# Two-layer adaptively modulated transformer trunk with attention mixers and gated FFNs

A Trainium2 kernel in Tile, and a series of changes to it. Each change is traced through the code, then its result is given.

The kernel runs six sublayers, an FFN, an attention mixer and an FFN in each of two layers, over 256 tokens held as two tiles `h`. One list, `stream`, mixes weight units with modulation units ("col" and "gate"); `load_next` keeps four raw tiles loaded, and `pump` takes the units in order, half by half. A weight half becomes a high and a low F32R tile, at most 23 slots being live, and `mm3` multiplies with three TensorE matmuls. Gate units accumulate on VectorE in the single `gacc` tile, which `gate_bcast` reduces over partitions with a matmul by `ones` into the single `gbc` tile for `residual`. Tile inserts the waits, and `tc.manual_schedule()` keeps the order in which the code issues the work.

## The inputs

The reference program's inputs, by name, type and shape:

~~~text
x: float32 [1, 256, 1024]
c: float32 [1, 1024]
ada_w: float32 [2, 1024, 9216]
ada_b: float32 [2, 9216]
norm_g: float32 [2, 3, 1024]
ffn_wg: float32 [2, 2, 1024, 2816]
ffn_wu: float32 [2, 2, 1024, 2816]
ffn_wd: float32 [2, 2, 2816, 1024]
w_in: float32 [2, 1024, 2304]
qk_g: float32 [2, 2, 64]
lam_p: float32 [2, 4, 64]
subln_g: float32 [2, 128]
w_ba: float32 [2, 512, 1024]
w_bb: float32 [2, 512, 1024]
w_gate: float32 [2, 1024, 2048]
b_gate: float32 [2, 2048]
w_o: float32 [2, 1024, 1024]
final_g: float32 [1024]
~~~

## The kernel

This version passes the check below. Parts that the changes do not touch are left out, as marked.

~~~python
import math
import numpy as np
import concourse.bass as bass
from concourse import mybir
from concourse.masks import make_identity
F32 = mybir.dt.float32
F32R = mybir.dt.float32r
AF = mybir.ActivationFunctionType
ALU = mybir.AluOpType
AX = mybir.AxisListType
P = 128
D = 1024
S = 256
L = 2
F = 2816
NS = F // 256
NK = D // P
EPS = 1e-6
RAW_BUFS = 4
NSLOT = 23
RAW_BUFS = 4
NB2 = 12
TAIL = 3
def trunk(tc, a):
    nc = tc.nc
    with (
        tc.tile_pool(name="wp", bufs=1) as wp,
        tc.tile_pool(name="sb", bufs=1) as sb,
        tc.tile_pool(name="ps", bufs=1, space=bass.MemoryType.PSUM) as ps,
        tc.manual_schedule(),
    ):
        uid = [0]
        live = {"w": 0, "a": 0}
        cap_w = [NSLOT]
        def nm(s):
            uid[0] += 1
            return f"{s}_{uid[0]}"
        def gen(name="gen"):
            return ps.tile([P, 512], F32, tag="gen", bufs=4, name=nm(name))
        def accb(name="acc"):
            return ps.tile([P, 512], F32, tag="acc", bufs=4, name=nm(name))
        def b2(name, shape=(P, 512), dt=F32):
            return sb.tile(list(shape), dt, tag="b2", bufs=NB2, name=nm(name))
        def slot(name, shape, dt=F32, kind="a"):
            live[kind] += 1
            assert live["w"] + live["a"] <= NSLOT, (name, live)
            return wp.tile(list(shape), dt, tag="w4", bufs=NSLOT, name=nm(name))
        def free(n=1, kind="a"):
            live[kind] -= n
        def small(name, shape, bufs=6):
            return sb.tile(list(shape), F32, tag=f"sm{int(np.prod(shape[1:]))}", bufs=bufs, name=nm(name))
        def const(name, shape, dt=F32):
            return sb.tile(list(shape), dt, tag=name, bufs=1, name=name)
        def mm3(out, Lh, Ll, Rh, Rl, start, stop):
            nc.tensor.matmul(out, Lh, Rh, start=start, stop=False, skip_group_check=True)
            nc.tensor.matmul(out, Ll, Rh, start=False, stop=False, skip_group_check=True)
            nc.tensor.matmul(out, Lh, Rl, start=False, stop=stop, skip_group_check=True)
        cb = const("cb", [P, D])
        nc.sync.dma_start(cb, a["c"].broadcast_to([P, D]))
        h = [const(f"h{t}", [P, D]) for t in range(2)]
        for t in range(2):
            nc.sync.dma_start(h[t], a["x"][t * P:(t + 1) * P, :])
        ccol = const("ccol", [P, NK])
        abc = const("abc", [P, L, 3, 2, NK])
        ngc = const("ngc", [P, L, 3, NK])
        ident = const("ident", [P, P])
        make_identity(nc, ident)
        ones = const("ones", [P, P])
        nc.gpsimd.memset(ones, 1.0)
        mhalf = const("mhalf", [P, 8])
        nc.gpsimd.memset(mhalf, -0.5)
        def pow_half(out, in_):
            nc.gpsimd.tensor_tensor(out, in_, mhalf[:, 0:in_.shape[1]], op=ALU.pow)
        SUBS = [(l, s) for l in range(L) for s in range(3)]
        def cols(l, s):
            return [("col", l, s, w, u) for u in range(4) for w in (1, 0)]
        def gates(l, s):
            return [("gate", l, s, u) for u in range(4)]
        def weights(l, s):
            if s == 1:
                q = [("in", l, 0, 0), ("in", l, 0, 1), ("kv", l)]
                q += [("in", l, i, k) for i in (1, 2, 3) for k in range(2)]
                q += [("gt", l, j) for j in range(8)]
                q += [("wb", l, 0), ("wb", l, 1), ("wo", l, 0), ("wb", l, 2), ("wb", l, 3)]
                q += [("wo", l, j) for j in (1, 2, 3)]
                return q
            w = s // 2
            q = []
            for i in range(NS):
                q += [("gu", l, w, i, 0), ("gu", l, w, i, 1)]
                if i > 0:
                    q.append(("dn", l, w, i - 1))
            return q + [("dn", l, w, NS - 1)]
        ada_in = {
            (0, 0): gates(0, 0) + cols(0, 1),
            (0, 1): gates(0, 1) + cols(0, 2),
            (0, 2): gates(0, 2) + cols(1, 0) + gates(1, 0),
            (1, 0): cols(1, 1) + gates(1, 1),
            (1, 1): cols(1, 2),
            (1, 2): gates(1, 2),
        }
        stream = []
        for l, s in SUBS:
            w = weights(l, s)
            ad = list(ada_in[(l, s)])
            if (l, s) == (0, 0):
                c = cols(0, 0)
                g = [("gu", 0, 0, i, k) for k in range(2) for i in range(3)]
                stream += c[0:2] + g[0:2] + c[2:4] + g[2:3] + c[4:6] + g[3:5] + c[6:8] + g[5:6]
                w = [u for u in w if u not in g]
                lo, hi = 2, len(w) - 8
            elif s == 1:
                lo, hi = 3, len(w) - 4
            else:
                lo, hi = 3, len(w) - 8
            n = len(ad)
            put = 0
            for i, u in enumerate(w):
                stream.append(u)
                want = n if i >= hi else (0 if i < lo else (i - lo + 1) * n // (hi - lo))
                while put < want:
                    stream.append(ad[put])
                    put += 1
        SRC = {
            "in": lambda u: a["w_in5"][u[1], u[2], u[3]],
            "kv": lambda u: a["w_kv"][u[1]],
            "gt": lambda u: a["w_gate"][u[1], u[2]],
            "wb": lambda u: a["w_b"][u[1], u[2]],
            "wo": lambda u: a["w_o"][u[1], u[2]],
            "gu": lambda u: a["w_gu"][u[1], u[2], u[3], u[4]],
            "dn": lambda u: a["w_d"][u[1], u[2], u[3]],
            "col": lambda u: a["ada_t"][u[1], u[2], u[3], u[4]],
            "gate": lambda u: a["ada_g"][u[1], u[2], u[3]],
        }
        raws = {}
        nload = [0]
        def load_next():
            if nload[0] < len(stream):
                u = stream[nload[0]]
                nload[0] += 1
                raw = wp.tile([P, 2048], F32, tag="raw", bufs=RAW_BUFS, name=nm("raw"))
                nc.sync.dma_start(raw, SRC[u[0]](u))
                raws[u] = raw
        mods = {}
        def mod_of(l, s):
            if (l, s) not in mods:
                mods[(l, s)] = {
                    "raw": [sb.tile([P, NK], F32, tag=f"mraw{w}", bufs=3, name=nm("mraw")) for w in range(2)],
                    "a": sb.tile([P, NK], F32, tag="ma", bufs=3, name=nm("ma")),
                    "sh": sb.tile([P, NK], F32, tag="msh", bufs=3, name=nm("msh")),
                }
            return mods[(l, s)]
        def ada_col(u, r, i):
            _, l, s, which, uu = u
            m = mod_of(l, s)
            col = m["raw"][which]
            k = 2 * uu + i
            nc.vector.tensor_tensor_reduce(r, r, cb, 1.0, 0.0, op0=ALU.mult, op1=ALU.add, accum_out=col[:, k:k + 1])
            if i == 1:
                k = slice(2 * uu, 2 * uu + 2)
                if which == 0:
                    nc.vector.tensor_tensor(m["sh"][:, k], col[:, k], abc[:, l, s, 0, k], op=ALU.add)
                else:
                    tmp = small("sc1", (P, 2))
                    nc.vector.tensor_tensor(tmp, col[:, k], abc[:, l, s, 1, k], op=ALU.add)
                    nc.vector.scalar_tensor_tensor(m["a"][:, k], tmp, 1.0, ngc[:, l, s, k], op0=ALU.add, op1=ALU.mult)
        def ada_gate(u, r, i):
            _, l, s, uu = u
            m = mod_of(l, s)
            if uu == 0 and i == 0:
                if owed:
                    gate_bcast(*owed[0])
                owed.append((l, s))
                m["gacc"] = sb.tile([P, D], F32, tag="gacc", bufs=1, name=nm("gacc"))
                nc.gpsimd.memset(m["gacc"], 0.0)
                nc.scalar.dma_start(m["gacc"][0:1, :], a["ada_b_row"][l, s:s + 1, :])
            acc = m["gacc"]
            k = 2 * uu + i
            nc.vector.scalar_tensor_tensor(acc, r, ccol[:, k:k + 1], acc, op0=ALU.mult, op1=ALU.add)
        owed = []
        def gate_bcast(l, s):
            m = mods[(l, s)]
            if (l, s) not in owed:
                return
            owed.remove((l, s))
            m["g"] = sb.tile([P, D], F32, tag="gbc", bufs=1, name=nm("gbc"))
            for hf in range(2):
                bank = gen("gb")
                nc.tensor.matmul(bank, ones, m["gacc"][:, hf * 512:(hf + 1) * 512], start=True, stop=True)
                nc.scalar.mul(m["g"][:, hf * 512:(hf + 1) * 512], bank, 0.5)
        halves = {}
        pos = [0, 0]
        def pump(n=1):
            while n > 0 and pos[0] < len(stream):
                u = stream[pos[0]]
                isw = u[0] not in ("col", "gate")
                if isw and live["w"] + 2 > min(cap_w[0], NSLOT - live["a"]):
                    return False
                i = pos[1]
                r = raws[u][:, i * 1024:(i + 1) * 1024]
                if isw:
                    hi = slot("whi", (P, 1024), F32R, "w")
                    lo = slot("wlo", (P, 1024), F32R, "w")
                    nc.scalar.copy(hi, r)
                    nc.vector.tensor_tensor(lo, r, hi.bitcast(F32), op=ALU.subtract)
                    halves[u + (i,)] = (hi, lo)
                elif u[0] == "col":
                    ada_col(u, r, i)
                else:
                    ada_gate(u, r, i)
                n -= 1
                if i == 1:
                    pos[0] += 1
                    pos[1] = 0
                    del raws[u]
                    load_next()
                else:
                    pos[1] = 1
            return True
        def half(u, i):
            while u + (i,) not in halves:
                assert pump(1), (u, live)
            return halves[u + (i,)]
        def done(u, i, n=2):
            del halves[u + (i,)]
            free(2, "w")
            pump(n)
        class Norm:
            def __init__(self, t):
                self.t = t
                self.ssq = small("ssq", (P, 2))
            def square(self, hf):
                junk = b2("sq")
                nc.scalar.activation(junk, h[self.t][:, hf * 512:(hf + 1) * 512], AF.Square, scale=1.0 / 32.0,
                                     accum_out=self.ssq[:, hf:hf + 1])
            def stats(self):
                ms = small("ms", (P, 1))
                nc.vector.tensor_scalar(ms, self.ssq[:, 0:1], self.ssq[:, 1:2], EPS, op0=ALU.add, op1=ALU.add)
                self.rstd = small("rstd", (P, 1))
                pow_half(self.rstd, ms)
            def scale(self):
                self.xs = []
                for hf in range(2):
                    xs = b2("xs")
                    nc.vector.tensor_scalar(xs, h[self.t][:, hf * 512:(hf + 1) * 512], self.rstd[:, 0:1], None, op0=ALU.mult)
                    self.xs.append(xs)
            def transposes(self):
                self.banks = []
                for hf in range(2):
                    bank = gen("nt")
                    for i in range(4):
                        nc.tensor.transpose(bank[:, i * P:(i + 1) * P], self.xs[hf][:, i * P:(i + 1) * P], ident)
                    self.banks.append(bank)
            def modulate(self, l, s, nT):
                m = mods[(l, s)]
                nh, nl = nT
                tok = slice(self.t * P, (self.t + 1) * P)
                for hf in range(2):
                    bank = self.banks[hf]
                    for i in range(4):
                        k = hf * 4 + i
                        nc.scalar.activation(nh[:, k, tok], bank[:, i * P:(i + 1) * P], AF.Identity,
                                             bias=m["sh"][:, k:k + 1], scale=m["a"][:, k:k + 1])
                for hf in range(2):
                    bank = self.banks[hf]
                    nf = b2("nf")
                    for i in range(4):
                        k = hf * 4 + i
                        nc.vector.tensor_scalar(nf[:, i * P:(i + 1) * P], bank[:, i * P:(i + 1) * P],
                                                m["a"][:, k:k + 1], m["sh"][:, k:k + 1], op0=ALU.mult, op1=ALU.add)
                    kk = slice(hf * 4, hf * 4 + 4)
                    nc.vector.tensor_tensor(nl[:, kk, tok], nf.rearrange("p (k x) -> p k x", k=4),
                                            nh[:, kk, tok].bitcast(F32), op=ALU.subtract)
        def new_nT():
            return (sb.tile([P, NK, S], F32R, tag="nh", bufs=1, name=nm("nh")),
                    sb.tile([P, NK, S], F32R, tag="nl", bufs=1, name=nm("nl")))
        def residual(l, s, t, hf, acc):
            g = mods[(l, s)]["g"]
            x = slice(hf * 512, (hf + 1) * 512)
            tmp = b2("res")
            nc.vector.tensor_tensor(tmp, acc, g[:, x], op=ALU.mult)
            nc.vector.tensor_tensor(h[t][:, x], h[t][:, x], tmp, op=ALU.add)
        def boundary(i, acc, order0, order1, nT_next):
            l, s = SUBS[i]
            n = [Norm(0), Norm(1)]
            def run(t, order):
                for emit, hf in order:
                    emit()
                    if hf is not None:
                        residual(l, s, t, hf, acc[t][hf])
                        n[t].square(hf)
            run(0, order0)
            n[0].stats()
            n[0].scale()
            pump(1)
            cut = next(j for j, o in enumerate(order1) if o[1] is not None) + 1
            run(1, order1[:cut])
            if nT_next is not None:
                n[0].transposes()
                n[0].modulate(*SUBS[i + 1], nT_next)
            else:
                finish(n[0])
            run(1, order1[cut:])
            n[1].stats()
            n[1].scale()
            pump(2)
            if nT_next is None:
                finish(n[1])
            return n[1]
        def new_hT():
            return (sb.tile([P, 2, S], F32R, tag="hh", bufs=3, name=nm("hh")),
                    sb.tile([P, 2, S], F32R, tag="hl", bufs=3, name=nm("hl")))
        def tok_mm(bank, ncol, unit_of, nT, t, last):
            nh, nl = nT
            tok = slice(t * P, (t + 1) * P)
            for k in range(NK):
                u, i, c = unit_of(k)
                wh, wl = half(u, i)
                mm3(bank, nh[:, k, tok], nl[:, k, tok], wh[:, c:c + ncol], wl[:, c:c + ncol], k == 0, k == NK - 1)
                if last and (k == NK - 1 or unit_of(k + 1)[0:2] != (u, i)):
                    done(u, i, 0)
                if k in ((2, 5, 7) if ncol == 512 else (7,)):
                    pump(1)
        def gate_up_mm(g, u, unit, nT, ks, drop=True):
            nh, nl = nT
            for k in ks:
                un, i = unit(k)
                wh, wl = half(un, i)
                for c in range(2):
                    for j, bank in ((0, g), (1, u)):
                        w = slice((k % 2) * 512 + j * 256 + c * P, (k % 2) * 512 + j * 256 + (c + 1) * P)
                        mm3(bank[:, c * 256:(c + 1) * 256], wh[:, w], wl[:, w], nh[:, k, :], nl[:, k, :],
                            k == 0 and c == 0, k == NK - 1)
                if k % 2 == 1:
                    done(un, i)
        def gate_up_act(g, u):
            hh, hl = new_hT()
            sg = b2("sg")
            nc.scalar.activation(sg, g, AF.Silu)
            nc.vector.tensor_tensor(sg, u, sg, op=ALU.mult)
            sv = sg.rearrange("p (c x) -> p c x", c=2)
            nc.scalar.copy(hh, sv)
            nc.vector.tensor_tensor(hl, sv, hh.bitcast(F32), op=ALU.subtract)
            return hh, hl
        def ffn(i, nT, norm1, first, nT_next):
            l, s = SUBS[i]
            w = s // 2
            acc = []
            hT = {}
            consts = None
            def down_mm(idx, t, hf, last):
                u = ("dn", l, w, idx)
                wh, wl = half(u, hf)
                hh, hl = hT[idx]
                tok = slice(t * P, (t + 1) * P)
                for c in range(2):
                    x = slice(c * 512, (c + 1) * 512)
                    mm3(acc[t][hf], hh[:, c, tok], hl[:, c, tok], wh[:, x], wl[:, x],
                        idx == 0 and c == 0, idx == NS - 1 and c == 1)
                if last is not None:
                    done(u, hf, last)
            def down(idx):
                if not acc:
                    acc.extend([[accb("dn") for _ in range(2)] for _ in range(2)])
                for hf in range(2):
                    down_mm(idx, 0, hf, None)
                    down_mm(idx, 1, hf, 2)
            if first is not None:
                for idx, x in enumerate(first()):
                    hT[idx] = x
                start = 3
                down(0)
                down(1)
            else:
                start = 1
                hts = []
                for t in range(2):
                    bank = accb("gu")
                    tok_mm(bank, 512, lambda k: (("gu", l, w, 0, k // 4), (k // 2) % 2, (k % 2) * 512), nT, t, t == 1)
                    if t == 0:
                        norm1.transposes()
                        norm1.modulate(l, s, nT)
                    sg = b2("sg", (P, 256))
                    nc.scalar.activation(sg, bank[:, 0:256], AF.Silu)
                    ht = b2("ht", (P, 256))
                    nc.vector.tensor_tensor(ht, bank[:, 256:512], sg, op=ALU.mult)
                    hts.append(ht)
            def unit(idx):
                return lambda k: (("gu", l, w, idx, k // 4), (k // 2) % 2)
            for idx in range(start, NS):
                g, u = gen("g"), gen("u")
                gate_up_mm(g, u, unit(idx), nT, range(4))
                if idx == 1:
                    tb = gen("tb")
                    for t in range(2):
                        for c in range(2):
                            nc.tensor.transpose(tb[:, c * 256 + t * P:c * 256 + (t + 1) * P], hts[t][:, c * P:(c + 1) * P], ident)
                    tv = tb.rearrange("p (c x) -> p c x", c=2)
                    hh, hl = new_hT()
                    nc.scalar.copy(hh, tv)
                    nc.vector.tensor_tensor(hl, tv, hh.bitcast(F32), op=ALU.subtract)
                    hT[0] = (hh, hl)
                gate_up_mm(g, u, unit(idx), nT, range(4, NK))
                hT[idx] = gate_up_act(g, u)
                if idx - 1 < NS - TAIL:
                    down(idx - 1)
                if idx == 4 and s == 0:
                    consts = mixer_loads(l)
                if idx == 7:
                    gate_bcast(l, s)
                    if s == 0:
                        consts = mixer_consts(l, consts)
            T = list(range(NS - TAIL, NS))
            o0 = [(lambda hf=hf: down_mm(T[0], 0, hf, None), None) for hf in range(2)]
            for hf in range(2):
                for j in T[1:]:
                    o0.append((lambda j=j, hf=hf: down_mm(j, 0, hf, None), hf if j == T[-1] else None))
            o1 = []
            for hf in range(2):
                for j in T:
                    o1.append((lambda j=j, hf=hf: down_mm(j, 1, hf, 0), hf if j == T[-1] else None))
            return boundary(i, acc, o0, o1, nT_next), consts
        mc = {}
        def mixer_loads(l):
            if not mc:
                for name in ("cos", "sin"):
                    mc[name] = const(name, [P, 2, 64])
                    nc.scalar.dma_start(mc[name], a[name])
                mc["dist"] = const("dist", [P, 2, S])
                nc.scalar.dma_start(mc["dist"], a["dist"])
            g = sb.tile([P, 2, 64], F32, tag="qkg", bufs=1, name=nm("qkg"))
            nc.scalar.dma_start(g.rearrange("p a b -> p (a b)"), a["qk_g"][l:l + 1, :].broadcast_to([P, P]))
            lp = sb.tile([P, 256], F32, tag="lp", bufs=1, name=nm("lp"))
            nc.scalar.dma_start(lp, a["lam_p"][l:l + 1, :].broadcast_to([P, 256]))
            bg = sb.tile([P, 16], F32, tag="bg", bufs=1, name=nm("bg"))
            nc.scalar.dma_start(bg, a["b_gate_col"][l])
            sg = sb.tile([P, 1], F32, tag="subg", bufs=1, name=nm("subg"))
            nc.scalar.dma_start(sg, a["subln_col"][l])
            return g, lp, bg, sg
        def mixer_consts(l, loaded):
            g, lp, bg, sg = loaded
            cos, sin = mc["cos"], mc["sin"]
            lam_init = 0.8 - 0.6 * float(np.exp(-0.3 * l))
            C, Sn = [], []
            for w in range(2):
                ct = sb.tile([P, 2, 64], F32, tag=f"ropec{w}", bufs=1, name=nm("ropec"))
                st = sb.tile([P, 2, 64], F32, tag=f"ropes{w}", bufs=1, name=nm("ropes"))
                for t in range(2):
                    nc.vector.tensor_tensor(ct[:, t, :], cos[:, t, :], g[:, w, :], op=ALU.mult)
                    gv = g[:, w, :].rearrange("p (s f i) -> p s f i", s=2, f=2)
                    sv = sin[:, t, :].rearrange("p (s f i) -> p s f i", s=2, f=2)
                    ov = st[:, t, :].rearrange("p (s f i) -> p s f i", s=2, f=2)
                    for f in range(2):
                        nc.vector.tensor_tensor(ov[:, :, f, :], sv[:, :, f, :], gv[:, :, 1 - f, :], op=ALU.mult)
                C.append(ct)
                Sn.append(st)
            lv = lp.rearrange("p (a b d) -> p a b d", a=2, b=2)
            pr = b2("lpr", (P, 2, 64))
            nc.vector.tensor_tensor(pr, lv[:, :, 0, :], lv[:, :, 1, :], op=ALU.mult)
            ls = small("ls", (P, 2))
            nc.vector.tensor_reduce(ls, pr, axis=AX.X, op=ALU.add)
            nc.vector.tensor_scalar(bg, bg, 0.5, None, op0=ALU.mult)
            nc.vector.tensor_scalar(sg, sg, 1.0 - lam_init, None, op0=ALU.mult)
            def lam():
                le = small("le", (P, 2))
                nc.scalar.activation(le, ls, AF.Exp)
                nlam = sb.tile([P, 1], F32, tag="nlam", bufs=1, name=nm("nlam"))
                lt = small("lt", (P, 1))
                nc.vector.tensor_tensor(lt, le[:, 0:1], le[:, 1:2], op=ALU.subtract)
                nc.vector.tensor_scalar(nlam, lt, lam_init, -1.0, op0=ALU.add, op1=ALU.mult)
                return nlam
            return C, Sn, bg, sg, lam
        def mixer(i, nT, norm1, consts, nT_next):
            l = SUBS[i][0]
            nh, nl = nT
            dist = mc["dist"]
            C, Sn, bg, subg, lam = consts
            cap_w[0] = 12
            def proj(name, t):
                idx = {"qa": 0, "qd": 1, "kd": 2, "vd": 3}[name]
                bank = accb("pj")
                tok_mm(bank, 512, lambda k: (("in", l, idx, k // 4), (k // 2) % 2, (k % 2) * 512), nT, t, t == 1)
                return bank
            def proj_kv(t):
                bank = gen("kv")
                tok_mm(bank[:, 0:256], 256, lambda k: (("kv", l), k // 4, (k % 4) * 256), nT, t, t == 1)
                return bank
            def head_rstd(src, nheads):
                n = nheads * 64
                sq = b2("hsq", (P, n))
                nc.scalar.activation(sq, src, AF.Square, scale=0.125)
                ms = small("hms", (P, nheads))
                nc.vector.tensor_reduce(ms, sq.rearrange("p (h d) -> p h d", d=64), axis=AX.X, op=ALU.add)
                nc.vector.tensor_scalar(ms, ms, EPS, None, op0=ALU.add)
                r = small("hr", (P, nheads))
                pow_half(r, ms)
                return r
            def rope(src, nheads, w, t):
                n = nheads * 64
                sv = src.rearrange("p (h s f i) -> p h s f i", s=2, f=2, i=16)
                ct = C[w][:, t, :].rearrange("p (h d) -> p h d", h=1).broadcast_to([P, nheads, 64])
                st = Sn[w][:, t, :].rearrange("p (h s f i) -> p h s f i", h=1, s=2, f=2)
                q1 = b2("q1", (P, n))
# ... lines 504 to 507 left out
                for f in range(2):
                    nc.vector.tensor_tensor(q2v[:, :, :, f, :], sv[:, :, :, 1 - f, :],
                                            st[:, :, :, f, :].broadcast_to([P, nheads, 2, 16]), op=ALU.mult)
                return q1, q2
            def to_T(src, dst, t, n):
                bank = gen("tt")
                for i in range(n):
                    nc.tensor.transpose(bank[:, i * P:(i + 1) * P], src[:, i * P:(i + 1) * P], ident)
                nc.scalar.copy(dst[:, 0:n, t * P:(t + 1) * P], bank[:, 0:n * P].rearrange("p (k x) -> p k x", k=n))
            st = {"qsc": {}, "qr": {}, "kr": {}}
            kaT = sb.tile([P, 1, S], F32, tag="kaT", bufs=1, name=nm("kaT"))
            va = sb.tile([P, 2, P], F32, tag="va", bufs=1, name=nm("va"))
            def post_q(t, bank):
                r = head_rstd(bank, 8)
                q1, q2 = rope(bank, 8, 0, t)
                qr = b2("qr")
                nc.vector.tensor_tensor(qr.rearrange("p (j v d) -> p v j d", v=2, d=64),
                                        q1.rearrange("p (v j d) -> p v j d", v=2, d=64),
                                        q2.rearrange("p (v j d) -> p v j d", v=2, d=64), op=ALU.add)
                sc = sb.tile([P, 2, 4], F32, tag="qsc", bufs=2, name=nm("qsc"))
                nc.vector.tensor_scalar(sc, r.rearrange("p (v j) -> p v j", v=2), 0.125, None, op0=ALU.mult)
                st["qsc"][t], st["qr"][t] = sc, qr
            def post_kv(t, bank):
                r = head_rstd(bank[:, 0:P], 2)
                q1, q2 = rope(bank[:, 0:P], 2, 1, t)
                nc.vector.tensor_tensor(q1, q1, q2, op=ALU.add)
                nc.scalar.copy(va[:, t, :], bank[:, P:256])
                kr = b2("kr", (P, P))
                for v in range(2):
                    nc.vector.tensor_scalar(kr[:, v * 64:(v + 1) * 64], q1[:, v * 64:(v + 1) * 64], r[:, v:v + 1], None, op0=ALU.mult)
                st["kr"][t] = kr
# ... lines 539 to 561 left out
            def a_norm(jj, t):
                for v in range(2):
                    p = probs[jj, v, t]
                    rs = small("rs", (P, 2))
                    nc.vector.reciprocal(rs, sums[jj, v, t])
                    for i in range(2):
                        x = slice(i * 256, (i + 1) * 256)
                        nc.vector.tensor_scalar(p[:, x], p[:, x], rs[:, i:i + 1], None, op0=ALU.mult)
            pTs = {}
            def a_T(jj, i):
                for v in range(2):
                    bank = gen("pt")
                    for t in range(2):
                        for c in range(2):
                            nc.tensor.transpose(bank[:, c * 256 + t * P:c * 256 + (t + 1) * P],
                                                probs[jj, v, t][:, i * 256 + c * P:i * 256 + (c + 1) * P], ident)
                    pT = b2("pT")
                    nc.scalar.copy(pT, bank)
                    pTs[i, v] = pT
# ... lines 581 to 595 left out
            def qk_copy(bank):
                src = b2("qk")
                nc.scalar.copy(src, bank)
                return src
# ... lines 600 to 624 left out
            def b_norm(hd):
                for t in range(2):
                    x, sm = xs[hd, t]
                    rs = small("rs", (P, 2))
                    nc.vector.reciprocal(rs, sm)
                    c1 = small("c1", (P, 1))
                    nc.vector.tensor_tensor(c1, rs[:, 1:2], st["nlam"], op=ALU.mult)
                    nc.vector.tensor_scalar(x[:, 256:512], x[:, 256:512], c1[:, 0:1], None, op0=ALU.mult)
                    nc.vector.scalar_tensor_tensor(x[:, 0:256], x[:, 0:256], rs[:, 0:1], x[:, 256:512], op0=ALU.mult, op1=ALU.add)
            def b_T(hd):
                bank = gen("wt")
                for t in range(2):
                    for c in range(2):
                        nc.tensor.transpose(bank[:, c * 256 + t * P:c * 256 + (t + 1) * P], xs[hd, t][0][:, c * P:(c + 1) * P], ident)
                if hd % 2 == 0:
                    wTs["pair"] = slot("wT", (P, 2, 2, S))
                wTs[hd] = wTs["pair"][:, hd % 2]
                nc.scalar.copy(wTs[hd], bank.rearrange("p (c x) -> p c x", c=2))
# ... lines 643 to 678 left out
            def gate_mm(j, hf):
                if hf == 0:
                    gbank[j] = accb("gt")
                bank = gbank[j]
                for k in range(hf * 4, hf * 4 + 4):
                    wh, wl = half(("gt", l, j), hf)
                    for b in range(2):
                        w = slice((k % 4) * 256 + b * P, (k % 4) * 256 + (b + 1) * P)
                        mm3(bank[:, b * 256:(b + 1) * 256], wh[:, w], wl[:, w], nh[:, k, :], nl[:, k, :],
                            k == 0 and b == 0, k == NK - 1)
                done(("gt", l, j), hf, 1 + hf)
                if hf == 1:
                    if j % 2 == 0:
                        gts["pair"] = slot("gt", (P, 2, 2, S))
                    gt = gts["pair"][:, j % 2]
                    for b in range(2):
                        nc.scalar.activation(gt[:, b, :], bank[:, b * 256:(b + 1) * 256], AF.Tanh,
                                             bias=bg[:, b * 8 + j:b * 8 + j + 1], scale=0.5)
                    gts[j] = gt
            qa = [proj("qa", 0), None]
            norm1.transposes()
            norm1.modulate(l, 1, nT)
            kv = [proj_kv(0), None]
            st["nlam"] = lam()
# ... lines 703 to 782 left out
            def merge(jj):
# ... lines 784 to 794 left out
                for j2 in range(2):
# ... lines 796 to 800 left out
                    nc.vector.tensor_tensor(m[:, j2, 1, :], mv[:, 0, :], m[:, j2, 0, :].bitcast(F32), op=ALU.subtract)
                    ms_.append(m[:, j2])
                free(1)
            acc = []
            def wo(u, t, hf, last):
                if not acc:
                    acc.extend([[accb("wo") for _ in range(2)] for _ in range(2)])
                un = ("wo", l, u)
                tok = slice(t * P, (t + 1) * P)
                wh, wl = half(un, hf)
                for i in range(2):
                    k = u * 2 + i
                    x = slice(i * 512, (i + 1) * 512)
                    mm3(acc[t][hf], ms_[k][:, 0, tok], ms_[k][:, 1, tok], wh[:, x], wl[:, x], k == 0, k == 7)
                if last is not None:
                    done(un, hf, last)
            merge(0)
            merge(1)
            cap_w[0] = NSLOT
            for hf in range(2):
                wo(0, 0, hf, None)
# ... lines 822 to 824 left out
            free(4)
            o0 = [(lambda hf=hf: wo(1, 0, hf, None), None) for hf in range(2)]
            for hf in range(2):
                for u in (2, 3):
                    o0.append((lambda u=u, hf=hf: wo(u, 0, hf, None), hf if u == 3 else None))
            o1 = []
            for hf in range(2):
                for u in (1, 2, 3):
                    o1.append((lambda u=u, hf=hf: wo(u, 1, hf, 0), hf if u == 3 else None))
            n1 = boundary(i, acc, o0, o1, nT_next)
            free(4)
            return n1
        fin = {}
        def finish(n):
            if "g" not in fin:
                fin["g"] = sb.tile([P, D], F32, tag="gacc", bufs=1, name=nm("fgb"))
                nc.scalar.dma_start(fin["g"], a["final_g"].broadcast_to([P, D]))
            for hf in range(2):
                x = slice(hf * 512, (hf + 1) * 512)
                y = b2("y")
                nc.vector.tensor_tensor(y, n.xs[hf], fin["g"][:, x], op=ALU.mult)
                nc.sync.dma_start(a["out"][n.t * P:(n.t + 1) * P, x], y)
        def first(nT):
            nh, nl = nT
            banks = [[accb("g0"), accb("u0")] for _ in range(2)] + [[gen("g0"), gen("u0")]]
            def mod_k(u):
                pump(4)
                m = mods[(0, 0)]
                nf = b2("nf", (P, 2, S))
                for i in range(2):
                    k = 2 * u + i
                    src = xsT[k // 4][:, k % 4, :]
                    nc.scalar.activation(nh[:, k, :], src, AF.Identity, bias=m["sh"][:, k:k + 1], scale=m["a"][:, k:k + 1])
                    nc.vector.tensor_scalar(nf[:, i, :], src, m["a"][:, k:k + 1], m["sh"][:, k:k + 1], op0=ALU.mult, op1=ALU.add)
                kk = slice(2 * u, 2 * u + 2)
                nc.vector.tensor_tensor(nl[:, kk, :], nf, nh[:, kk, :].bitcast(F32), op=ALU.subtract)
            def go(sl, u):
                g, ub = banks[sl]
                for k in (2 * u, 2 * u + 1):
                    un, i = ("gu", 0, 0, sl, k // 4), (k // 2) % 2
                    wh, wl = half(un, i)
                    for c in range(2):
                        for j, bank in ((0, g), (1, ub)):
                            w = slice((k % 2) * 512 + j * 256 + c * P, (k % 2) * 512 + j * 256 + (c + 1) * P)
                            mm3(bank[:, c * 256:(c + 1) * 256], wh[:, w], wl[:, w], nh[:, k, :], nl[:, k, :],
                                k == 0 and c == 0, k == NK - 1)
                done(un, i, 0)
            mod_k(0)
            pump(4)
            go(0, 0)
            go(1, 0)
            mod_k(1)
            go(0, 1)
            go(1, 1)
            pump(2)
            go(2, 0)
            go(2, 1)
            mod_k(2)
            free(1)
            pump(4)
            go(0, 2)
            go(1, 2)
            mod_k(3)
            free(1)
            go(0, 3)
            hTs = [gate_up_act(*banks[0])]
            go(1, 3)
            hTs.append(gate_up_act(*banks[1]))
            pump(2)
            go(2, 2)
            go(2, 3)
            hTs.append(gate_up_act(*banks[2]))
            pump(4)
            return hTs
        for _ in range(RAW_BUFS):
            load_next()
        nc.scalar.dma_start(ccol, a["c_col"])
        nc.scalar.dma_start(abc, a["ada_b_col"])
        nc.scalar.dma_start(ngc, a["norm_g_col"])
        nc.scalar.activation(cb, cb, AF.Silu)
        nT = new_nT()
        xsT = [slot("xsT", (P, 4, S)) for _ in range(2)]
        for t in range(2):
            n = Norm(t)
            n.square(0)
            n.square(1)
            n.stats()
            n.scale()
            n.transposes()
            for hf in range(2):
                nc.scalar.copy(xsT[hf][:, :, t * P:(t + 1) * P], n.banks[hf].rearrange("p (k x) -> p k x", k=4))
        nc.scalar.activation(ccol, ccol, AF.Silu)
        norm1 = None
        consts = None
        for i, (l, s) in enumerate(SUBS):
            nxt = new_nT() if i + 1 < len(SUBS) else None
            if s == 1:
                norm1 = mixer(i, nT, norm1, consts, nxt)
            else:
                norm1, consts = ffn(i, nT, norm1, (lambda nT=nT: first(nT)) if i == 0 else None, nxt)
            nT = nxt
def _tables():
    pos = np.arange(S)
    row = (pos // 64 - (S // 64) // 2).astype(np.float32)
    col = (pos % 64 - 32).astype(np.float32)
    e = np.arange(0, 32, 2, dtype=np.float32) / np.float32(32)
    inv = (np.float32(1.0) / np.power(np.float32(10000.0), e, dtype=np.float32)).astype(np.float32)
    ar = (row[:, None] * inv).astype(np.float32).astype(np.float64)
    ac = (col[:, None] * inv).astype(np.float32).astype(np.float64)
    cos = np.concatenate([np.cos(ar), np.cos(ar), np.cos(ac), np.cos(ac)], 1).astype(np.float32)
    sin = np.concatenate([-np.sin(ar), np.sin(ar), -np.sin(ac), np.sin(ac)], 1).astype(np.float32)
    dist = np.abs(pos[:, None] - pos[None, :]).astype(np.float32)
    def tiles(v):
        return np.ascontiguousarray(v.reshape(2, P, -1).transpose(1, 0, 2))
    return {"cos": tiles(cos), "sin": tiles(sin), "dist": tiles(dist)}
def _layout(x, c, ada_w, ada_b, norm_g, ffn_wg, ffn_wu, ffn_wd, w_in, qk_g, lam_p, subln_g, w_ba, w_bb, w_gate, b_gate,
            w_o, final_g):
    o = {}
    def put(name, v):
        o[name] = np.ascontiguousarray(v)
    put("x", x[0])
    put("c", c)
    put("c_col", c.reshape(NK, P).T)
    ab = ada_b.reshape(L, 3, 3, D)
    put("ada_b_col", ab[:, :, 0:2].reshape(L, 3, 2, NK, P).transpose(4, 0, 1, 2, 3))
    put("ada_b_row", ab[:, :, 2])
    put("norm_g_col", norm_g.reshape(L, 3, NK, P).transpose(3, 0, 1, 2))
    aw = ada_w.reshape(L, D, 3, 3, D)
    put("ada_t", aw[:, :, :, 0:2].reshape(L, D, 3, 2, 4, 2, P).transpose(0, 2, 3, 4, 6, 5, 1).reshape(L, 3, 2, 4, P, 2048))
# ... lines 954 to 972 left out
def kernel(**inputs):
# ... lines 974 to 979 left out
    for name, v in data.items():
        arrays[f"in_{name}_dram"] = v
        aps[name] = nc.dram_tensor(f"in_{name}_dram", v.shape, mybir.dt.from_np(v.dtype), kind="ExternalInput").ap()
    aps["out"] = nc.dram_tensor("out_0_dram", (S, D), F32, kind="ExternalOutput").ap()
# ... lines 984 to 988 left out
~~~

## The check

Each version is built for the chip and then run in the instruction-level simulator with its race detector on. The run must end, and the outputs must be finite and agree with the reference within bounds. A version can fail by a data race (a PSUM bank conflict among them), a semaphore race, a deadlock, NaN or inf, wrong values, a read of memory that it has not written, or a refusal by the build. The simulator fills memory that was never written with NaN and refuses most reads of bytes that still belong to an earlier tile. Tile gives a tile its slot at its first write; tiles of one tag take their slots in the order in which the code first writes them, while other ready work may be reordered; a deadlock over slots is found when the kernel is built.

## Change 1, to the kernel above

This one passes the check and is taken as given; some later changes start from it.

~~~diff
--- before.py
+++ after.py
@@ -173,7 +173,7 @@
                 owed.append((l, s))
                 m["gacc"] = sb.tile([P, D], F32, tag="gacc", bufs=1, name=nm("gacc"))
                 nc.gpsimd.memset(m["gacc"], 0.0)
-                nc.scalar.dma_start(m["gacc"][0:1, :], a["ada_b_row"][l, s:s + 1, :])
+                nc.sync.dma_start(m["gacc"][0:1, :], a["ada_b_row"][l, s:s + 1, :])
             acc = m["gacc"]
             k = 2 * uu + i
             nc.vector.scalar_tensor_tensor(acc, r, ccol[:, k:k + 1], acc, op0=ALU.mult, op1=ALU.add)
@@ -319,7 +319,7 @@
                 mm3(bank, nh[:, k, tok], nl[:, k, tok], wh[:, c:c + ncol], wl[:, c:c + ncol], k == 0, k == NK - 1)
                 if last and (k == NK - 1 or unit_of(k + 1)[0:2] != (u, i)):
                     done(u, i, 0)
-                if k in ((2, 5, 7) if ncol == 512 else (7,)):
+                if ncol * (k + 1) % 2048 == 0:
                     pump(1)
         def gate_up_mm(g, u, unit, nT, ks, drop=True):
             nh, nl = nT
@@ -404,12 +404,10 @@
                 hT[idx] = gate_up_act(g, u)
                 if idx - 1 < NS - TAIL:
                     down(idx - 1)
-                if idx == 4 and s == 0:
-                    consts = mixer_loads(l)
-                if idx == 7:
+                if idx == 6:
                     gate_bcast(l, s)
                     if s == 0:
-                        consts = mixer_consts(l, consts)
+                        consts = mixer_consts(l)
             T = list(range(NS - TAIL, NS))
             o0 = [(lambda hf=hf: down_mm(T[0], 0, hf, None), None) for hf in range(2)]
             for hf in range(2):
@@ -421,25 +419,22 @@
                     o1.append((lambda j=j, hf=hf: down_mm(j, 1, hf, 0), hf if j == T[-1] else None))
             return boundary(i, acc, o0, o1, nT_next), consts
         mc = {}
-        def mixer_loads(l):
+        def mixer_consts(l):
             if not mc:
                 for name in ("cos", "sin"):
                     mc[name] = const(name, [P, 2, 64])
-                    nc.scalar.dma_start(mc[name], a[name])
+                    nc.sync.dma_start(mc[name], a[name])
                 mc["dist"] = const("dist", [P, 2, S])
-                nc.scalar.dma_start(mc["dist"], a["dist"])
+                nc.sync.dma_start(mc["dist"], a["dist"])
+            cos, sin = mc["cos"], mc["sin"]
             g = sb.tile([P, 2, 64], F32, tag="qkg", bufs=1, name=nm("qkg"))
-            nc.scalar.dma_start(g.rearrange("p a b -> p (a b)"), a["qk_g"][l:l + 1, :].broadcast_to([P, P]))
+            nc.sync.dma_start(g.rearrange("p a b -> p (a b)"), a["qk_g"][l:l + 1, :].broadcast_to([P, P]))
             lp = sb.tile([P, 256], F32, tag="lp", bufs=1, name=nm("lp"))
-            nc.scalar.dma_start(lp, a["lam_p"][l:l + 1, :].broadcast_to([P, 256]))
+            nc.sync.dma_start(lp, a["lam_p"][l:l + 1, :].broadcast_to([P, 256]))
             bg = sb.tile([P, 16], F32, tag="bg", bufs=1, name=nm("bg"))
-            nc.scalar.dma_start(bg, a["b_gate_col"][l])
+            nc.sync.dma_start(bg, a["b_gate_col"][l])
             sg = sb.tile([P, 1], F32, tag="subg", bufs=1, name=nm("subg"))
-            nc.scalar.dma_start(sg, a["subln_col"][l])
-            return g, lp, bg, sg
-        def mixer_consts(l, loaded):
-            g, lp, bg, sg = loaded
-            cos, sin = mc["cos"], mc["sin"]
+            nc.sync.dma_start(sg, a["subln_col"][l])
             lam_init = 0.8 - 0.6 * float(np.exp(-0.3 * l))
             C, Sn = [], []
             for w in range(2):
@@ -686,7 +681,7 @@
                         w = slice((k % 4) * 256 + b * P, (k % 4) * 256 + (b + 1) * P)
                         mm3(bank[:, b * 256:(b + 1) * 256], wh[:, w], wl[:, w], nh[:, k, :], nl[:, k, :],
                             k == 0 and b == 0, k == NK - 1)
-                done(("gt", l, j), hf, 1 + hf)
+                done(("gt", l, j), hf, 1)
                 if hf == 1:
                     if j % 2 == 0:
                         gts["pair"] = slot("gt", (P, 2, 2, S))
@@ -838,7 +833,7 @@
         def finish(n):
             if "g" not in fin:
                 fin["g"] = sb.tile([P, D], F32, tag="gacc", bufs=1, name=nm("fgb"))
-                nc.scalar.dma_start(fin["g"], a["final_g"].broadcast_to([P, D]))
+                nc.sync.dma_start(fin["g"], a["final_g"].broadcast_to([P, D]))
             for hf in range(2):
                 x = slice(hf * 512, (hf + 1) * 512)
                 y = b2("y")
@@ -898,9 +893,9 @@
             return hTs
         for _ in range(RAW_BUFS):
             load_next()
-        nc.scalar.dma_start(ccol, a["c_col"])
-        nc.scalar.dma_start(abc, a["ada_b_col"])
-        nc.scalar.dma_start(ngc, a["norm_g_col"])
+        nc.sync.dma_start(ccol, a["c_col"])
+        nc.sync.dma_start(abc, a["ada_b_col"])
+        nc.sync.dma_start(ngc, a["norm_g_col"])
         nc.scalar.activation(cb, cb, AF.Silu)
         nT = new_nT()
         xsT = [slot("xsT", (P, 4, S)) for _ in range(2)]
~~~

## Change 2, on top of change 1

~~~diff
--- before.py
+++ after.py
@@ -92,11 +92,11 @@
                     q.append(("dn", l, w, i - 1))
             return q + [("dn", l, w, NS - 1)]
         ada_in = {
-            (0, 0): gates(0, 0) + cols(0, 1),
-            (0, 1): gates(0, 1) + cols(0, 2),
+            (0, 0): gates(0, 0) + cols(0, 1) + gates(0, 1),
+            (0, 1): cols(0, 2),
             (0, 2): gates(0, 2) + cols(1, 0) + gates(1, 0),
-            (1, 0): cols(1, 1) + gates(1, 1),
-            (1, 1): cols(1, 2),
+            (1, 0): cols(1, 1) + gates(1, 1) + cols(1, 2)[:4],
+            (1, 1): cols(1, 2)[4:],
             (1, 2): gates(1, 2),
         }
         stream = []
@@ -110,7 +110,7 @@
                 w = [u for u in w if u not in g]
                 lo, hi = 2, len(w) - 8
             elif s == 1:
-                lo, hi = 3, len(w) - 4
+                lo, hi = 6, len(w) - 8
             else:
                 lo, hi = 3, len(w) - 8
             n = len(ad)
@@ -168,21 +168,14 @@
             _, l, s, uu = u
             m = mod_of(l, s)
             if uu == 0 and i == 0:
-                if owed:
-                    gate_bcast(*owed[0])
-                owed.append((l, s))
                 m["gacc"] = sb.tile([P, D], F32, tag="gacc", bufs=1, name=nm("gacc"))
                 nc.gpsimd.memset(m["gacc"], 0.0)
                 nc.sync.dma_start(m["gacc"][0:1, :], a["ada_b_row"][l, s:s + 1, :])
             acc = m["gacc"]
             k = 2 * uu + i
             nc.vector.scalar_tensor_tensor(acc, r, ccol[:, k:k + 1], acc, op0=ALU.mult, op1=ALU.add)
-        owed = []
         def gate_bcast(l, s):
             m = mods[(l, s)]
-            if (l, s) not in owed:
-                return
-            owed.remove((l, s))
             m["g"] = sb.tile([P, D], F32, tag="gbc", bufs=1, name=nm("gbc"))
             for hf in range(2):
                 bank = gen("gb")
@@ -300,6 +293,7 @@
                 n[0].modulate(*SUBS[i + 1], nT_next)
             else:
                 finish(n[0])
+            pump(1)
             run(1, order1[cut:])
             n[1].stats()
             n[1].scale()
@@ -318,9 +312,7 @@
                 wh, wl = half(u, i)
                 mm3(bank, nh[:, k, tok], nl[:, k, tok], wh[:, c:c + ncol], wl[:, c:c + ncol], k == 0, k == NK - 1)
                 if last and (k == NK - 1 or unit_of(k + 1)[0:2] != (u, i)):
-                    done(u, i, 0)
-                if ncol * (k + 1) % 2048 == 0:
-                    pump(1)
+                    done(u, i)
         def gate_up_mm(g, u, unit, nT, ks, drop=True):
             nh, nl = nT
             for k in ks:
@@ -347,7 +339,6 @@
             w = s // 2
             acc = []
             hT = {}
-            consts = None
             def down_mm(idx, t, hf, last):
                 u = ("dn", l, w, idx)
                 wh, wl = half(u, hf)
@@ -404,10 +395,8 @@
                 hT[idx] = gate_up_act(g, u)
                 if idx - 1 < NS - TAIL:
                     down(idx - 1)
-                if idx == 6:
+                if idx == (6 if l == 0 else 4):
                     gate_bcast(l, s)
-                    if s == 0:
-                        consts = mixer_consts(l)
             T = list(range(NS - TAIL, NS))
             o0 = [(lambda hf=hf: down_mm(T[0], 0, hf, None), None) for hf in range(2)]
             for hf in range(2):
@@ -417,7 +406,7 @@
             for hf in range(2):
                 for j in T:
                     o1.append((lambda j=j, hf=hf: down_mm(j, 1, hf, 0), hf if j == T[-1] else None))
-            return boundary(i, acc, o0, o1, nT_next), consts
+            return boundary(i, acc, o0, o1, nT_next)
         mc = {}
         def mixer_consts(l):
             if not mc:
@@ -681,7 +670,7 @@
                         w = slice((k % 4) * 256 + b * P, (k % 4) * 256 + (b + 1) * P)
                         mm3(bank[:, b * 256:(b + 1) * 256], wh[:, w], wl[:, w], nh[:, k, :], nl[:, k, :],
                             k == 0 and b == 0, k == NK - 1)
-                done(("gt", l, j), hf, 1)
+                done(("gt", l, j), hf)
                 if hf == 1:
                     if j % 2 == 0:
                         gts["pair"] = slot("gt", (P, 2, 2, S))
@@ -916,7 +905,11 @@
             if s == 1:
                 norm1 = mixer(i, nT, norm1, consts, nxt)
             else:
-                norm1, consts = ffn(i, nT, norm1, (lambda nT=nT: first(nT)) if i == 0 else None, nxt)
+                norm1 = ffn(i, nT, norm1, (lambda nT=nT: first(nT)) if i == 0 else None, nxt)
+                if s == 0:
+                    pass
+            if i + 1 < len(SUBS) and SUBS[i + 1][1] == 1:
+                consts = mixer_consts(SUBS[i + 1][0])
             nT = nxt
 def _tables():
     pos = np.arange(S)
~~~

The change moves some gate and column units to earlier sublayers, removes the `owed` bookkeeping, changes pumping, broadcasts at `idx == 4` in layer 1, and builds mixer constants after `ffn`. Two things are to be checked: whether each `gate_bcast` reads the single-buffered `gacc` before the next gate's `memset` is issued, and whether all `gates(1, 2)` units are accumulated when `gate_bcast(1, 2)` runs.

In `(0, 2)` `want` is `(i-2)*16//22` and reaches 13 at weight 20, `("gu", 0, 1, 7, 0)`, where `gates(1, 0)` start. From weight 2 to there stand 19 weight and 12 modulation units, 62 halves. The four `done(u, i)` of `tok_mm` pump 8, `idx` 1 to 4 pump 12 each, and `gate_up_mm` of `idx` 5 pumps 8: 64. A full pool, 11 halves ahead, gets there too. The new `memset` is thus issued before `gate_up_act` of `idx` 5.

It needs the one `gacc` slot, held until `gate_bcast(0, 2)` at `idx == 6`. Its `scalar_tensor_tensor` waits on VectorE, which `tc.manual_schedule()` keeps in code order, so `hl` of `idx` 5 stays behind it. `down(5)` needs `hl`, and TensorE has `down(5)` before the broadcast's matmuls. The circle is closed over one slot.

A second fault is `gate_bcast(1, 2)` at `idx == 4`: its units follow weights 8, 13, 19 and 24, so at most two are in `gacc`. The build stops at the deadlock before any value exists.

Verdict: it deadlocks.

Result: the version deadlocked.

~~~text
DeadlockException: Deadlock detected!
Tile gacc_912_5134 (needed by I-5135, InstMemset from kernel.py::172) is waiting for a slot of tag 'gacc' of pool 'sb' (bufs=1); all of that tag's slots are held by gacc_780_4290.
If the tiles on a line above must be live at the same time, raise bufs= for their tag or give some of them another tag.
  line 972, in kernel: with _tile.TileContext(nc) as tc:
~~~

## Change 3, on top of change 1

This one passes the check and is taken as given; a later change starts from it.

~~~diff
--- before.py
+++ after.py
@@ -92,11 +92,11 @@
                     q.append(("dn", l, w, i - 1))
             return q + [("dn", l, w, NS - 1)]
         ada_in = {
-            (0, 0): gates(0, 0) + cols(0, 1),
-            (0, 1): gates(0, 1) + cols(0, 2),
+            (0, 0): gates(0, 0) + cols(0, 1) + gates(0, 1) + cols(0, 2)[:4],
+            (0, 1): cols(0, 2)[4:],
             (0, 2): gates(0, 2) + cols(1, 0) + gates(1, 0),
-            (1, 0): cols(1, 1) + gates(1, 1),
-            (1, 1): cols(1, 2),
+            (1, 0): cols(1, 1) + gates(1, 1) + cols(1, 2),
+            (1, 1): [],
             (1, 2): gates(1, 2),
         }
         stream = []
@@ -110,7 +110,7 @@
                 w = [u for u in w if u not in g]
                 lo, hi = 2, len(w) - 8
             elif s == 1:
-                lo, hi = 3, len(w) - 4
+                lo, hi = len(w) - 9, len(w) - 3
             else:
                 lo, hi = 3, len(w) - 8
             n = len(ad)
@@ -833,7 +833,7 @@
         def finish(n):
             if "g" not in fin:
                 fin["g"] = sb.tile([P, D], F32, tag="gacc", bufs=1, name=nm("fgb"))
-                nc.sync.dma_start(fin["g"], a["final_g"].broadcast_to([P, D]))
+                nc.scalar.dma_start(fin["g"], a["final_g"].broadcast_to([P, D]))
             for hf in range(2):
                 x = slice(hf * 512, (hf + 1) * 512)
                 y = b2("y")
@@ -893,9 +893,9 @@
             return hTs
         for _ in range(RAW_BUFS):
             load_next()
-        nc.sync.dma_start(ccol, a["c_col"])
-        nc.sync.dma_start(abc, a["ada_b_col"])
-        nc.sync.dma_start(ngc, a["norm_g_col"])
+        nc.scalar.dma_start(ccol, a["c_col"])
+        nc.scalar.dma_start(abc, a["ada_b_col"])
+        nc.scalar.dma_start(ngc, a["norm_g_col"])
         nc.scalar.activation(cb, cb, AF.Silu)
         nT = new_nT()
         xsT = [slot("xsT", (P, 4, S)) for _ in range(2)]
~~~

## Change 4, on top of change 3

~~~diff
--- before.py
+++ after.py
@@ -168,21 +168,14 @@
             _, l, s, uu = u
             m = mod_of(l, s)
             if uu == 0 and i == 0:
-                if owed:
-                    gate_bcast(*owed[0])
-                owed.append((l, s))
                 m["gacc"] = sb.tile([P, D], F32, tag="gacc", bufs=1, name=nm("gacc"))
                 nc.gpsimd.memset(m["gacc"], 0.0)
                 nc.sync.dma_start(m["gacc"][0:1, :], a["ada_b_row"][l, s:s + 1, :])
             acc = m["gacc"]
             k = 2 * uu + i
             nc.vector.scalar_tensor_tensor(acc, r, ccol[:, k:k + 1], acc, op0=ALU.mult, op1=ALU.add)
-        owed = []
         def gate_bcast(l, s):
             m = mods[(l, s)]
-            if (l, s) not in owed:
-                return
-            owed.remove((l, s))
             m["g"] = sb.tile([P, D], F32, tag="gbc", bufs=1, name=nm("gbc"))
             for hf in range(2):
                 bank = gen("gb")
@@ -833,7 +826,7 @@
         def finish(n):
             if "g" not in fin:
                 fin["g"] = sb.tile([P, D], F32, tag="gacc", bufs=1, name=nm("fgb"))
-                nc.scalar.dma_start(fin["g"], a["final_g"].broadcast_to([P, D]))
+                nc.sync.dma_start(fin["g"], a["final_g"].broadcast_to([P, D]))
             for hf in range(2):
                 x = slice(hf * 512, (hf + 1) * 512)
                 y = b2("y")
@@ -893,9 +886,9 @@
             return hTs
         for _ in range(RAW_BUFS):
             load_next()
-        nc.scalar.dma_start(ccol, a["c_col"])
-        nc.scalar.dma_start(abc, a["ada_b_col"])
-        nc.scalar.dma_start(ngc, a["norm_g_col"])
+        nc.sync.dma_start(ccol, a["c_col"])
+        nc.sync.dma_start(abc, a["ada_b_col"])
+        nc.sync.dma_start(ngc, a["norm_g_col"])
         nc.scalar.activation(cb, cb, AF.Silu)
         nT = new_nT()
         xsT = [slot("xsT", (P, 4, S)) for _ in range(2)]
~~~

The change removes the `owed` list, so `gate_bcast` runs only at its explicit calls and always broadcasts, and moves four small loads to the sync queue. Two things are to be checked: whether each sublayer's `gate_bcast` is issued before `ada_gate` first writes the next tile in the one `gacc` slot, and whether `ccol`, `abc` and `ngc` arrive behind the initial `raw` loads without a circular wait.

In `(1, 0)` `ad` has 20 units, `cols(1, 1)`, `gates(1, 1)` and `cols(1, 2)`, and `want` is `(i-2)*20//22`. It reaches 9 at weight 12, `("gu", 1, 0, 4, 1)`, so the first `gates(1, 1)` unit stands before weight 13, `("dn", 1, 0, 3)`. The single `gacc` slot then holds the tile of `(1, 0)`, which `gate_bcast` reads at `idx == 6`.

The new tile's `nc.gpsimd.memset` waits for that slot, and the unit's `scalar_tensor_tensor` on VectorE waits for the `memset`. `tc.manual_schedule()` keeps code order, and the Trainium skill's page "TensorE: Matmul & The Clock Gate" gives VectorE a strict FIFO. The `lo` subtraction of weight 13 is behind it. `down(3)` at `idx` 4 needs that `lo`, and TensorE meets `down(3)` before the broadcast's matmuls at `idx == 6`. Those matmuls alone free the slot, so the circle is closed: one slot, one holder, one waiter.

The other place is clean: the four initial raw tiles and `ccol`, `abc` and `ngc` all go to fresh slots, so those loads wait for no reader.

Verdict: it deadlocks.

Result: the version deadlocked.

~~~text
DeadlockException: Deadlock detected!
Tile gacc_1142_6713 (needed by I-6714, InstMemset from kernel.py::172) is waiting for a slot of tag 'gacc' of pool 'sb' (bufs=1); all of that tag's slots are held by gacc_915_5189.
If the tiles on a line above must be live at the same time, raise bufs= for their tag or give some of them another tag.
  line 972, in kernel: with _tile.TileContext(nc) as tc:
~~~

## Change 5, on top of change 1

~~~diff
--- before.py
+++ after.py
@@ -92,11 +92,11 @@
                     q.append(("dn", l, w, i - 1))
             return q + [("dn", l, w, NS - 1)]
         ada_in = {
-            (0, 0): gates(0, 0) + cols(0, 1),
-            (0, 1): gates(0, 1) + cols(0, 2),
+            (0, 0): gates(0, 0) + cols(0, 1) + gates(0, 1),
+            (0, 1): cols(0, 2),
             (0, 2): gates(0, 2) + cols(1, 0) + gates(1, 0),
-            (1, 0): cols(1, 1) + gates(1, 1),
-            (1, 1): cols(1, 2),
+            (1, 0): cols(1, 1) + gates(1, 1) + cols(1, 2)[:4],
+            (1, 1): cols(1, 2)[4:],
             (1, 2): gates(1, 2),
         }
         stream = []
@@ -110,7 +110,7 @@
                 w = [u for u in w if u not in g]
                 lo, hi = 2, len(w) - 8
             elif s == 1:
-                lo, hi = 3, len(w) - 4
+                lo, hi = 6, len(w) - 8
             else:
                 lo, hi = 3, len(w) - 8
             n = len(ad)
~~~

The change moves `gates(0, 1)` and half of `cols(1, 2)` into earlier FFN streams and shifts the range over which mixer streams interleave modulation units. Two things are to be checked: whether starting `gates(0, 1)` in the first FFN finds the previous `gacc` complete and broadcasts it through `owed`, and whether the early `cols(1, 2)` writes find free slots among the three of `mraw`, `ma` and `msh`.

`pump` walks `stream` in order, and `(0, 0)` lists `gates(0, 0)`, `cols(0, 1)`, then `gates(0, 1)`. When `ada_gate` meets `uu == 0 and i == 0` of `(0, 1)`, the eight `scalar_tensor_tensor` writes of `gates(0, 0)` are issued. If `owed` holds `(0, 0)`, `gate_bcast(*owed[0])` issues the two matmuls that read `gacc` before the `memset`, and the call at `idx == 6` returns at `if (l, s) not in owed`. If `idx == 6` came first, `owed` is empty and the reads are already issued. Either way the one slot passes on after complete data was read.

The tags `mraw0`, `mraw1`, `ma` and `msh` have three slots, taken at first write. `cols(1, 2)` are the sixth set and follow `(0, 2)`, the third. In `(1, 0)` `want` reaches 13 at weight 20, `("gu", 1, 0, 7, 0)`, which `pump`, at most 11 halves ahead, meets inside that FFN. The last `modulate` on `(0, 2)` stands at the start of the preceding FFN. At most `(1, 0)`, `(1, 1)` and `(1, 2)` hold slots then: three sets for three.

Verdict: it passes the check.

Result: the version passed the check.

## Change 6, on top of change 5

~~~diff
--- before.py
+++ after.py
@@ -300,6 +300,7 @@
                 n[0].modulate(*SUBS[i + 1], nT_next)
             else:
                 finish(n[0])
+            pump(1)
             run(1, order1[cut:])
             n[1].stats()
             n[1].scale()
@@ -347,7 +348,6 @@
             w = s // 2
             acc = []
             hT = {}
-            consts = None
             def down_mm(idx, t, hf, last):
                 u = ("dn", l, w, idx)
                 wh, wl = half(u, hf)
@@ -404,10 +404,8 @@
                 hT[idx] = gate_up_act(g, u)
                 if idx - 1 < NS - TAIL:
                     down(idx - 1)
-                if idx == 6:
+                if idx == (6 if l == 0 else 4):
                     gate_bcast(l, s)
-                    if s == 0:
-                        consts = mixer_consts(l)
             T = list(range(NS - TAIL, NS))
             o0 = [(lambda hf=hf: down_mm(T[0], 0, hf, None), None) for hf in range(2)]
             for hf in range(2):
@@ -417,7 +415,7 @@
             for hf in range(2):
                 for j in T:
                     o1.append((lambda j=j, hf=hf: down_mm(j, 1, hf, 0), hf if j == T[-1] else None))
-            return boundary(i, acc, o0, o1, nT_next), consts
+            return boundary(i, acc, o0, o1, nT_next)
         mc = {}
         def mixer_consts(l):
             if not mc:
@@ -681,7 +679,7 @@
                         w = slice((k % 4) * 256 + b * P, (k % 4) * 256 + (b + 1) * P)
                         mm3(bank[:, b * 256:(b + 1) * 256], wh[:, w], wl[:, w], nh[:, k, :], nl[:, k, :],
                             k == 0 and b == 0, k == NK - 1)
-                done(("gt", l, j), hf, 1)
+                done(("gt", l, j), hf)
                 if hf == 1:
                     if j % 2 == 0:
                         gts["pair"] = slot("gt", (P, 2, 2, S))
@@ -916,7 +914,11 @@
             if s == 1:
                 norm1 = mixer(i, nT, norm1, consts, nxt)
             else:
-                norm1, consts = ffn(i, nT, norm1, (lambda nT=nT: first(nT)) if i == 0 else None, nxt)
+                norm1 = ffn(i, nT, norm1, (lambda nT=nT: first(nT)) if i == 0 else None, nxt)
+                if s == 0:
+                    pass
+            if i + 1 < len(SUBS) and SUBS[i + 1][1] == 1:
+                consts = mixer_consts(SUBS[i + 1][0])
             nT = nxt
 def _tables():
     pos = np.arange(S)
~~~

The change calls `gate_bcast` at `idx == 4` in layer 1, builds mixer constants after `ffn` returns, adds a pump in `boundary`, and pumps two per `gate_mm` half. Two things are to be checked: whether `mixer_consts` can load and compute its tiles at the later point before `mixer` reads them, and whether `gacc` holds all `gates(1, 2)` contributions when `gate_bcast(1, 2)` reads it.

The main loop calls `mixer_consts(SUBS[i + 1][0])` after `ffn` returns for `i` 0 and 3, and `mixer` runs in the next iteration. Layer 1's constants reuse `bufs=1` tiles whose readers are in layer 0's `mixer_consts` and `mixer`, issued before the `ffn` of `(0, 2)`. Loads, VectorE products and readers thus stand in that order, and Tile's dependencies keep it. This place holds.

In `(1, 2)` `ad` is the four units of `gates(1, 2)` and `want` is `(i-2)*4//22`, so they follow weights 8, 13, 19 and 24. At `idx == 4` `gate_bcast(1, 2)` comes after `down(3)`, which consumes weight 13. `pump` refuses a weight half when `live["w"] + 2` exceeds 23, so at most 11 halves are ahead: weights 14 to 18 and the first half of 19.

The third and fourth units lie beyond that point. The broadcast therefore reads a `gacc` with at most four of its eight `k` terms, and `owed.remove((l, s))` leaves no later broadcast. `residual` scales the last FFN's output by this incomplete gate, and the output is wrong.

Verdict: it gives wrong values.

Result: the version gave wrong values.

~~~text
output 0 (1, 256, 1024): relative error 3.403e-01 (under 2e-2 is asked for); farthest at (0, 48, 339): -19.387697219848633 for 8.037201881408691
~~~
